# A change to a kernel

A Trainium2 kernel in raw Bass. Each change is traced through the code before it is run; then its result is given, and at the end why.

## The inputs

From the reference program:

~~~python
D_MODEL = 1024
BATCH = 1
SEQ = 256
DEPTH = 2
GRID_W = 64
CTX_LEN = 256
N_BRANCH = 3
BRANCH_W = 1024
Q_BLOCK = 128
EPS = 1e-6
ROPE_BASE = 10000.0
NEG_INF = -1e30
MLA_HEADS = 8
MLA_NOPE = 64
MLA_ROPE = 32
MLA_V = 128
MLA_Q_RANK = 384
MLA_KV_RANK = 256
DIFF_HEADS = 8
DIFF_HD = 64
DIFF_V = 2 * DIFF_HD
SWA_HEADS = 16
SWA_KV_HEADS = 4
SWA_GROUP = SWA_HEADS // SWA_KV_HEADS
SWA_HD = 64
WINDOW = 128
IN_SPLITS = (MLA_Q_RANK, MLA_KV_RANK, MLA_ROPE,
             DIFF_HEADS * 2 * DIFF_HD, DIFF_HEADS * 2 * DIFF_HD, DIFF_HEADS * DIFF_V,
             SWA_HEADS * SWA_HD, SWA_KV_HEADS * SWA_HD, SWA_KV_HEADS * SWA_HD,
             N_BRANCH * BRANCH_W, N_BRANCH * D_MODEL)
D_IN = sum(IN_SPLITS)
DEPTH_2 = 4
N_MIXERS = 3
CHUNK = 128
A_WIDTH = 2 * D_MODEL
A_GROUPS = 8
A_GROUP_DIM = A_WIDTH // A_GROUPS
HEAD_DIM = 128
B_HEADS = D_MODEL // HEAD_DIM
B_PATTERNS = ((128, 1), (512, 4), (2048, 16))
N_B_GROUPS = len(B_PATTERNS)
B_WIDTH = B_HEADS * HEAD_DIM
def setup_inputs(seed=0):
    out = dict(first_inputs(seed))
    for name, value in second_inputs(seed + 1).items():
        if name != "x":
            out[name + "_2"] = value
    return out
def setup_inputs(seed=0):
    import zlib
    import numpy as np
    out = dict(_drawn_inputs(seed))
    spreads = {}
    factors = {'b_mod': 3.304,
     'norm_g': 3.666,
     'mla_q_norm': 8.0,
     'mla_kv_norm': 8.0,
     'diff_subln': 6.383,
     'swa_sink': 8.0,
     'b_q_gain_2': 5.345,
     'b_k_gain_2': 6.35}
    for name, (base, spread) in spreads.items():
        noise = np.random.default_rng([zlib.crc32(name.encode()), seed]).standard_normal(out[name].shape)
        drawn = base * np.exp(spread * noise) if base else spread * noise
        out[name] = __import__('jax').numpy.asarray(drawn.astype(out[name].dtype))
    for name, factor in factors.items():
        out[name] = (out[name] * factor).astype(out[name].dtype)
    return out
~~~

## The kernel

This version passes the check below. Parts that the changes do not touch are left out, as marked.

~~~python
import math
from contextlib import ExitStack
import concourse.bass as bass
import numpy as np
from concourse import mybir
F32 = mybir.dt.float32
F32R = mybir.dt.float32r
ALU = mybir.AluOpType
ACT = mybir.ActivationFunctionType
AX_X = mybir.AxisListType.X
P = 128
D = 1024
KD = D // P
CTX_TILES = (0, 1)
LAT_TILES = (2, 3)
ALL_TILES = CTX_TILES + LAT_TILES
EPS = 1e-6
NEG = -1e30
QR, KVR, ROT, NOPE, MV, MH = 384, 256, 32, 64, 128, 8
MQ = NOPE + ROT
DH, DHD = 8, 64
# ... lines 22 to 28 stand in the diff
RAW_SLOTS = 5
PART_SLOTS = 4
KT = 2
LAG = 3
# ... lines 33 to 39 stand in the diff
VEC2 = {"b_s": 0, "c_scale": 16, "b_q": 32, "b_k": 35}
NVEC2 = 38
class Signals:
    def __init__(self, nc, ctx, known):
        self.nc, self.ctx, self.known = nc, ctx, known
        self.sems, self.count, self.seen = {}, {}, {}
    def sem(self, name):
        if name not in self.sems:
            self.sems[name] = self.ctx.enter_context(self.nc.semaphore(name))
        return self.sems[name]
    def up(self, name, key=None):
        self.count[name] = self.count.get(name, 0) + 1
        self.seen[name, key] = (name, self.count[name])
        return self.sem(name), 1
# ... lines 54 to 57 left out
    def at(self, name, key=None):
        if not self.known:
            return self.sem(name), 1
        other, value = self.known[name, key]
        if other == "emptied":
            return self.emptied(value)
        return self.sem(other), value
# ... lines 65 to 70 left out
    def filled(self, key):
        b, n = self.bank(key)
        return self.sem(f"bank{b}_filled"), n
    def emptied(self, key):
        b, n = self.bank(key)
        return self.sem(f"bank{b}_emptied"), n
    def empties(self, key):
        return self.sem(f"bank{self.bank(key)[0]}_emptied"), 1
class Unit:
    def __init__(self, kind, key, tiles, left, src, rows, col, width, **more):
        self.kind, self.key, self.tiles, self.left, self.width = kind, key, tiles, left, width
        kt = rows // P
        self.chunks = [(src, k, min(KT, kt - k), col, width) for k in range(0, kt, KT)]
        self.kt = kt
        self.more = more
        self.first = None
def plan():
    steps, chunks = [], []
    def gemm(*args, **more):
        u = Unit(*args, **more)
        u.first = len(chunks)
        chunks.extend(u.chunks)
        u.last = len(chunks) - 1
        steps.append(("gemm", u, None))
        modulation_due()
        return u
    def with_turn(before):
        n = max(n for n, step in enumerate(steps) if step[0] == "gemm")
        steps[n] = ("gemm", steps[n][1], before)
    owed = []
    def modulation_due():
        while owed:
            steps.append(("modulation",) + owed.pop(0))
# ... lines 104 to 116 stand in the diff
        else:
            steps.append(("norm", l, ALL_TILES))
# ... lines 119 to 127 stand in the diff
        mod(l, 4 if l == 0 else 5)
        steps.append(("mla_norm", l, "q", qt))
# ... lines 130 to 158 left out
        for name, col, tiles in (("dq", OFF_DQ, qt), ("dk", OFF_DK, ALL_TILES)):
# ... lines 160 to 187 left out
    for i in range(4):
# ... lines 189 to 228 left out
        else:
# ... lines 230 to 239 left out
            for q in range(2):
                if q:
                    steps.append(("mask_spatial", 3))
                gemm("add", ("x2", i, q), LAT_TILES, ("wide", i), ("c_w_out_2", j), 2048, 512 * q, 512, j=q)
            steps.append(("spatial", 3))
    steps.append(("store",))
    return steps, chunks
# ... lines 247 to 254 stand in the diff
    return CTX_TILES if t in CTX_TILES else ALL_TILES
def qk_parts(u):
# ... lines 257 to 261 left out
def program(nc, dram, out, known):
    ctx = ExitStack()
    with ctx:
        S = Signals(nc, ctx, known)
        steps, chunks = plan()
        units = [s[1] for s in steps if s[0] == "gemm"]
        top = [(nc.sbuf_base + 63) // 64 * 64]
        def place(name, shape, dt=F32, at=None):
            size = 4 * int(np.prod(shape[1:]))
            where = top[0] if at is None else at
            if at is None:
                top[0] += (size + 31) // 32 * 32
            return nc.alloc_sbuf_tensor_at(name, shape, dt, offset=where)
        X_AT = top[0]
        X = place("x", [P, 4, D])
        H_AT = top[0]
        HH = place("h_high", [P, KD, 512], F32R)
        HL = place("h_low", [P, KD, 512], F32R)
        RAW = place("w_raw", [P, RAW_SLOTS, KT, 512])
# ... lines 281 to 286 left out
        R = top[0]
        K16 = 16384
        top[0] += 5 * K16
        QT = place("q_turned", [P, 8, 512], at=R)
        KTT = place("k_turned", [P, 8, 512], at=R + K16)
        V = place("v", [P, 4, D], at=R + 2 * K16)
        Y = place("y", [P, 4, D], at=R + 3 * K16)
# ... lines 294 to 296 left out
        MC = place("mla_c", [P, 4, QR + KVR + ROT], at=R + 3 * K16 + 20480)
        CH = place("c_high", [P, 5, 512], F32R, at=R + 3 * K16)
        CL = place("c_low", [P, 5, 512], F32R, at=R + 3 * K16 + 10240)
        XN = place("x_normed", [P, 4, D], at=R + 3 * K16)
        G = place("g", [P, 4, D], at=R + 2 * K16)
# ... lines 302 to 305 left out
        WIDEH = place("wide_high", [P, 16, 256], F32R, at=R + 2 * K16)
        WIDEL = place("wide_low", [P, 16, 256], F32R, at=R + 3 * K16)
# ... lines 308 to 310 left out
        QTB = place("b_q_turned", [P, NBG, BH, 256], at=R)
        KTB = place("b_k_turned", [P, NBG, BH, 256], at=R + 24576)
# ... lines 313 to 316 left out
        FNORM = place("final_norm_row", [P, D], at=X_AT + 4096)
# ... lines 318 to 320 left out
        IDENT = place("ident", [P, P])
        ONES = place("ones", [P, P])
        CSH = place("rope_hd", [P, 2, 2, 64])
        CSM = place("rope_mla", [P, 2, 2, 32])
        CSB = place("rope_b", [P, 2, 2, 32])
# ... lines 326 to 334 stand in the diff
        LAMV = place("lam_rows", [P, 2, 4, 64], at=R)
        LAMP = place("lam_products", [P, 2, 2, 64], at=R + 2048)
# ... lines 337 to 340 left out
        NM = place("neg_max", [P, 8, 2])
        LS = place("row_sums", [P, 2, 2, 16])
        ES = place("sink_exp", [P, 2, 16])
        RL = place("row_inverse", [P, 2, 2, 16])
        CC = place("map_ratio", [P, 4, 2])
# ... lines 346 to 352 stand in the diff
        POOL = {"wide": (0, 1, 2, 3), "turn": (4, 5), "out": (6, 7), "turn4": (4, 5, 6, 7)}
        def stage(n):
            return STG[:, 512 * (n % 4):512 * (n % 4) + 512]
        def spare(n):
            return STG[:, 2048 + 512 * (n % 2):2560 + 512 * (n % 2)]
        def ps(key):
            return banks[S.bank(key)[0]]
# ... lines 360 to 407 left out
        def chunk_src(c):
            (src, k, kt, col, width) = chunks[c]
            w = dram[src[0]]
            for i in src[1:]:
                w = w[i]
            return w[P * k:P * (k + kt), col:col + width].rearrange("(k p) n -> p k n", p=P)
        block = ctx.enter_context(nc.Block())
# ... lines 415 to 444 stand in the diff
                sp.dma_start(out[0, P * (t - 2):P * (t - 2) + P, :], X[:, t, :]).then_inc(S.sem("stored"), 16)
            sp.wait_ge(S.sem("stored"), 32)
        @block.gpsimd
        def _(pool):
            nc.gpsimd.memset(ONES[:, :], 1.0).then_inc(*S.up("ones"))
            def load(dst, src, name):
                pool.dma_start(dst, src).then_inc(S.sem(name), 16)
            for l in range(2):
                for n, name in enumerate(("diff_lq1", "diff_lk1", "diff_lq2", "diff_lk2")):
                    load(LAMV[:, l, n, :], dram[name][l:l + 1, :].to_broadcast([P, 64]), "small_landed")
                load(SINK[:, l, :], dram["swa_sink"][l:l + 1, :].to_broadcast([P, SH]), "small_landed")
            for n in range(2):
                load(CSH[:, n, :, :], dram["k_rope_hd"][n].rearrange("(t p) f -> p t f", p=P), "tables_landed")
# ... lines 458 to 464 stand in the diff
                    load(BGROW[:, n, g, :], dram[name][0, g:g + 1, 0:ROT].to_broadcast([P, ROT]), "b_mask_landed")
            load(FNORM[:, :], dram["final_norm"].unsqueeze(0).to_broadcast([P, D]), "b_mask_landed")
# ... lines 467 to 470 left out
            pool.wait_ge(*S.filled(("turn", "y", 1, 3, KD - 1)))
# ... lines 472 to 485 left out
        def _(pe):
# ... lines 487 to 499 left out
            def once(event):
                sem, value = event
                if (str(sem), value) not in waited:
                    waited.add((str(sem), value))
                    pe.wait_ge(sem, value)
            def gemm(u, turned):
                open_banks = {}
                for n, (src, k0, kt, col, width) in enumerate(u.chunks):
                    c = u.first + n
                    pe.wait_ge(*S.at("w_low", c))
                    slot = c % PART_SLOTS
                    for t in u.tiles:
                        if n == 0:
                            open_banks[t] = take("wide", (u.key, t))
                        b = open_banks[t]
                        for kk in range(kt):
                            k = k0 + kk
                            once(left_ready(u.left, k))
                            high, low = left_high_low(u.left, k, t)
                            o = banks[b][0:4 if u.left[0] == "cond" else P, 0:width]
                            wh, wl = WH[:, slot, kk, 0:width], WL[:, slot, kk, 0:width]
                            if low is None:
                                pe.matmul(o, high, wh, start=(k == 0), stop=False)
                                mm = pe.matmul(o, high, wl, start=False, stop=(k == u.kt - 1))
                                continue
                            pe.matmul(o, high, wh, start=(k == 0), stop=False)
                            pe.matmul(o, high, wl, start=False, stop=False)
                            mm = pe.matmul(o, low, wh, start=False, stop=(k == u.kt - 1))
                        if n == len(u.chunks) - 1:
                            mm.then_inc(*fills(b))
                            if t == u.tiles[-1]:
                                S.same("w_used", c, f"bank{b}_filled")
                        elif t == u.tiles[-1]:
                            mm.then_inc(*S.up("w_used", c))
                if turned:
                    turn_qk(turned)
            def turn(key, parts, pool="turn"):
                b = take(pool, key)
                for src, col in parts:
                    p, m = src.shape
# ... lines 540 to 551 stand in the diff
                once(S.emptied((("mod", l, j), 0)))
                turn(("turn", "mod", l, j), [(MODROW[:, P * f:P * f + P], 4 * f) for f in range(4)])
            def norm(l, tiles):
                pass
# ... lines 556 to 567 stand in the diff
            def mla_norm(l, part, tiles):
                pass
# ... lines 570 to 572 left out
                    turn(("turn", "c", l, k), [(MC[:, t, P * k:P * k + P], P * t) for t in tiles], "turn4")
            def turn_qk(u):
                width, pieces = qk_parts(u)
# ... lines 576 to 591 left out
            def attend(l, r, qt):
# ... lines 593 to 596 left out
                for i in range(len(todo) + LAG + 1):
# ... lines 598 to 615 left out
                    if i >= LAG + 1:
                        n_item = i - LAG - 1
                        t, h = todo[n_item]
                        g, gn = h // GROUP[r], h % GROUP[r]
# ... lines 620 to 626 stand in the diff
                            mm = pe.matmul(banks[open_bank][:, width * gn:width * gn + width],
                                           pt[:, P * n:P * n + P], V[:, kt, vcol:vcol + width],
# ... lines 629 to 762 left out
        def _(act):
            prepared = [0]
# ... lines 765 to 770 stand in the diff
            def prepare(upto):
                while prepared[0] < min(upto, len(chunks)):
                    c = prepared[0]
                    _, _, kt, _, width = chunks[c]
                    act.wait_ge(S.sem(f"w_landed{c % RAW_SLOTS}"), 16 * (c // RAW_SLOTS + 1))
                    if c >= PART_SLOTS:
                        act.wait_ge(*S.at("w_used", c - PART_SLOTS))
                    nc.scalar.activation(WH[:, c % PART_SLOTS, 0:kt, 0:width], RAW[:, c % RAW_SLOTS, 0:kt, 0:width],
                                         ACT.Copy).then_inc(*S.up("w_high", c))
                    prepared[0] += 1
# ... lines 781 to 786 left out
            def gemm(u, turned):
                prepare(u.last + PART_SLOTS)
                for n, t in enumerate(u.tiles):
                    take_out(u, t)
                    if turned:
                        turn_piece(turned, n)
                if turned:
                    for n in range(len(u.tiles), len(turned.tiles)):
                        turn_piece(turned, n)
# ... lines 796 to 802 left out
            def take_out(u, t):
                w = u.width
                for key in ((u.key, t),):
                    src = ps(key)
# ... lines 807 to 812 stand in the diff
                        if j == 1 and t == u.tiles[-1]:
                            last.then_inc(*S.up("squares", 1 if l == 0 else "final"))
# ... lines 815 to 822 left out
                    act.wait_ge(*S.filled(key))
# ... lines 824 to 892 left out
                    elif u.kind == "b_z":
                        j = u.more["j"]
                        nc.scalar.activation(YB[:, t - 2, 512 * j:512 * j + 512], src[:, :],
                                             ACT.Sigmoid, **x_scale(u, t)).then_inc(*S.up("b_sigmoid", key))
# ... lines 897 to 900 left out
                    elif u.kind == "c_z":
                        j = u.more["j"]
                        nc.scalar.activation(YC[:, t - 2, 512 * j:512 * j + 512], src[:, :],
                                             ACT.Sigmoid, **x_scale(u, t)).then_inc(*S.up("c_sigmoid", key))
            def vectors():
                for n, (dst, rows) in enumerate(((VCOL, NVEC), (VCOL2, NVEC2))):
# ... lines 907 to 915 stand in the diff
                act.wait_ge(*S.at("lam_sums"))
                link(nc.scalar.activation(LAMS[:, :, :], LAMS[:, :, :], ACT.Exp))
                S.same("lam_exp", None, "scalar_step")
            def modulation(l, j):
                pass
            def norm(l, tiles):
                for t in tiles if l != 1 else ():
# ... lines 923 to 929 stand in the diff
                    junk = XN[:, t, :] if l == 0 else JUNK[:, t - 2, :]
                    last = nc.scalar.activation(junk, X[:, t, :], ACT.Square, accum_out=STAT[:, 0, t:t + 1])
                if l != 1:
                    last.then_inc(*S.up("squares", l))
                act.wait_ge(*S.at("variance", l))
                a, b = tiles[0], tiles[-1] + 1
                nc.scalar.activation(STAT[:, 1, a:b], STAT[:, 1, a:b], ACT.Sqrt).then_inc(*S.up("deviation", l))
            def turn_h(l):
                for k in range(KD):
                    key = ("turn", "h", l, k)
# ... lines 940 to 950 stand in the diff
                act.wait_ge(*S.filled(key))
                if scale is None:
                    ins = nc.scalar.activation(dst, src, ACT.Copy)
                else:
                    ins = nc.scalar.activation(dst, src, ACT.Identity, scale=scale)
                ins.then_inc(*S.up("turned_high", key))
            def turn_h2(i):
                for k in range(0, KD, 2):
                    key = ("turn", "h2", i, k // 2)
                    act.wait_ge(*S.filled(key))
                    for q in range(2):
                        col = VEC["gain2"] + KD * i + k + q
                        last = nc.scalar.activation(HH[:, k + q, 0:256], ps(key)[:, 256 * q:256 * q + 256],
                                                    ACT.Identity, scale=VCOL[:, col:col + 1])
# ... lines 965 to 970 stand in the diff
                                                accum_out=STAT[:, 0, at + t:at + t + 1])
                    link(last)
                S.same("c_squares", (l, part), "scalar_step")
                act.wait_ge(*S.at("c_variance", (l, part)))
                nc.scalar.activation(STAT[:, 1, at + tiles[0]:at + 4], STAT[:, 1, at + tiles[0]:at + 4],
                                     ACT.Sqrt).then_inc(*S.up("c_deviation", (l, part)))
            def turn_c(l, part, tiles):
                for k in C_PIECES[part]:
                    key = ("turn", "c", l, k)
                    col = VEC["q_norm"] + 3 * l + k if k < 3 else VEC["kv_norm"] + 2 * l + k - 3
# ... lines 981 to 984 left out
            def turn_piece(u, n):
                width, pieces = qk_parts(u)
                for t in u.tiles[n:n + 1]:
# ... lines 988 to 996 left out
                    elif u.kind == "mla_kv":
                        j = u.more["j"]
                        ins = nc.scalar.copy(KTT[0:MQ, 2 * j:2 * j + 2, cols], src)
                    elif u.kind == "swa_k":
                        ins = nc.scalar.copy(KTT[:, 0:4, cols], src)
                    else:
                        j = u.more["j"]
                        if u.more["name"] == "dk":
                            ins = nc.scalar.copy(KTT[:, 4 * j:4 * j + 4, cols], src)
                        else:
                            ins = nc.scalar.mul(QT[:, 4 * j:4 * j + 4, cols], src, SCALE[1])
# ... lines 1008 to 1013 stand in the diff
                    if i < len(todo):
                        t, h = todo[i]
                        nk = P * len(key_tiles(t))
                        if i >= 4:
                            act.wait_ge(*S.filled(("pt", l, r, *todo[i - 4])))
                        for m in range(MAPS[r]):
                            key = ("s", l, r, t, h, m)
                            dst = stage(i) if m == 0 else take_spare()
# ... lines 1022 to 1026 left out
                        if r == 2:
                            nc.scalar.activation(ES[:, t % 2, h:h + 1], SINK[:, l, h:h + 1], ACT.Exp,
                                                 bias=NM[:, i % 8, 0:1]).then_inc(*S.up("sink_exp", (l, t, h)))
                    if i >= LAG and (r == 1 or (i - LAG) % 2):
                        turned(l, r, todo, i - LAG)
            def turned(l, r, todo, n):
# ... lines 1033 to 1035 left out
                if n >= 2:
                    act.wait_ge(*S.at("pt_used", (l, r, n - 2)))
                act.wait_ge(*S.filled(key))
# ... lines 1039 to 1044 stand in the diff
                    last = nc.scalar.activation(G[:, t, :], Y[:, t, :], ACT.Square)
                    last.then_inc(*S.up("head_squares", (l, t)))
                act.wait_ge(*S.at("head_variance", l))
                nc.scalar.activation(STAT[:, 1, 8 * qt[0]:32], STAT[:, 1, 8 * qt[0]:32],
                                     ACT.Sqrt).then_inc(*S.up("head_deviation", l))
            def turn_y(l, r, qt):
                a = P * qt[0]
                for k in range(KD):
                    key = ("turn", "y", l, r, k)
                    col = VEC["subln"] + l
# ... lines 1055 to 1077 left out
            def turn_wide(i, q):
                for h in range(2):
                    k = 4 * q + 2 * h
                    key = ("turn", "wide", i, k // 2)
                    if i == 2:
                        act.wait_ge(*S.filled(key))
                        for n in range(2):
                            col = VEC2["c_scale"] + k + n
                            last = nc.scalar.activation(WIDEH[:, k + n, :], ps(key)[:, 256 * n:256 * n + 256],
                                                        ACT.Identity, scale=VCOL2[:, col:col + 1])
                        last.then_inc(*S.up("turned_high", key))
# ... lines 1089 to 1094 stand in the diff
                    if i < len(todo):
                        t, h = todo[i]
# ... lines 1097 to 1134 left out
        def _(dve):
# ... lines 1136 to 1143 left out
            def prepare(upto):
                while prepared[0] < min(upto, len(chunks)):
                    c = prepared[0]
                    _, _, kt, _, width = chunks[c]
                    dve.wait_ge(*S.at("w_high", c))
                    s, r = c % PART_SLOTS, c % RAW_SLOTS
                    v.tensor_tensor(WL[:, s, 0:kt, 0:width], RAW[:, r, 0:kt, 0:width],
                                    WH[:, s, 0:kt, 0:width].bitcast(F32), ALU.subtract).then_inc(*S.up("w_low", c))
                    prepared[0] += 1
# ... lines 1153 to 1175 left out
            def gemm(u, turned):
                prepare(u.last + PART_SLOTS)
                for n, t in enumerate(u.tiles):
                    take_out(u, t)
                    if turned:
                        turn_piece(turned, n)
                if turned:
                    for n in range(len(u.tiles), len(turned.tiles)):
                        turn_piece(turned, n)
            def take_out(u, t):
                for key in ((u.key, t),):
# ... lines 1187 to 1228 left out
                        v.tensor_tensor(y, y, sg, ALU.mult).then_inc(*S.up("spare_read", key))
                        S.same(name, k2, "spare_read")
                    elif kind == "branch":
# ... lines 1232 to 1237 left out
                        else:
                            v.tensor_tensor(RT[:, :], src[:, :], G[:, t, cols], ALU.mult).then_inc(*S.empties(key))
# ... lines 1240 to 1242 left out
                    elif kind == "update":
                        l = u.more["l"]
                        s = 0 if t in CTX_TILES else 1
                        dve.wait_ge(*S.filled(key))
                        dve.wait_ge(*S.emptied(("gate", l, s, j)))
                        v.tensor_tensor(RT[:, :], src[:, :], GATE[:, s, cols], ALU.mult).then_inc(*S.empties(key))
# ... lines 1249 to 1254 stand in the diff
                        S.emptying("x_updated", (2 + u.key[1], t, j), key)
                    elif kind == "a_v":
                        spares[0] += 1
                        dve.wait_ge(*S.emptied(key))
                        v.memset(CC[:, 0, 0:1], 0.0).then_inc(*S.up("spare_read", key))
                        dve.wait_ge(*S.at("spare_read", key))
                    elif kind == "b_qk":
                        n = stage_no[key]
                        which, g = u.more["which"], u.more["g"]
# ... lines 1264 to 1291 left out
            def rope_in_place(x, n, width, cos, sin, key):
                half = width // 2
# ... lines 1294 to 1298 left out
                v.tensor_tensor(turned[:, :, 0:half], x[:, :, half:width], sa, ALU.mult)
                v.tensor_tensor(turned[:, :, half:width], x[:, :, 0:half], sb_, ALU.mult)
                link(v.tensor_tensor(scaled, x, cos.unsqueeze(1).to_broadcast([P, n, width]), ALU.mult))
# ... lines 1302 to 1313 stand in the diff
                                ALU.subtract).then_inc(*S.up("cond_split"))
            def small():
                dve.wait_ge(S.sem("small_landed"), 16 * 10)
                link(v.tensor_tensor(LAMP[:, :, :, :], LAMV[:, :, 0::2, :], LAMV[:, :, 1::2, :], ALU.mult))
                v.tensor_reduce(LAMS[:, :, :], LAMP[:, :, :, :], AX_X, ALU.add).then_inc(*S.up("lam_sums"))
# ... lines 1319 to 1328 left out
            def modulation(l, j):
# ... lines 1330 to 1339 left out
                if all((l, q) in modulated for q in range(4)) and ("h", l) not in modulated:
                    modulated.add(("h", l))
                    g = VCOL[:, VEC["norm_g"] + KD * l:VEC["norm_g"] + KD * l + KD].unsqueeze(2).to_broadcast([P, KD, 2])
                    v.scalar_tensor_tensor(out=HA[:, l, :, :], in0=MODV[:, l, KD:2 * KD, :], scalar=1.0, in1=g,
                                           op0=ALU.add, op1=ALU.mult).then_inc(*S.up("h_affine", l))
            def deviation(l, tiles):
# ... lines 1346 to 1349 left out
                v.tensor_scalar(STAT[:, 1, a:b], STAT[:, 0, a:b], 1.0 / D, EPS, ALU.mult,
                                ALU.add).then_inc(*S.up("variance", l))
                dve.wait_ge(*S.at("deviation", l))
                link(v.reciprocal(STAT[:, 2, a:b], STAT[:, 1, a:b]))
# ... lines 1354 to 1373 stand in the diff
                    dve.wait_ge(*S.at("turned_high", key))
                    for q in range(2):
                        col = VEC["gain2"] + KD * i + k + q
                        ins = v.scalar_tensor_tensor(out=HL[:, k + q, 0:256], in0=ps(key)[:, 256 * q:256 * q + 256],
                                                     scalar=VCOL[:, col:col + 1], in1=HH[:, k + q, 0:256].bitcast(F32),
                                                     op0=ALU.mult, op1=ALU.subtract)
                    ins.then_inc(*S.empties(key))
            def mla_norm(l, part, tiles):
                _, cols, at = C_PART[part]
# ... lines 1383 to 1465 left out
            def outputs(l, r, t, g):
# ... lines 1467 to 1470 left out
                dve.wait_ge(*S.filled(key))
                sums = LS[:, t % 2, 0, hs]
                if r == 2:
                    dve.wait_ge(*S.at("sink_exp", (l, t, n * g + n - 1)))
# ... lines 1475 to 1482 stand in the diff
            def head_norm(l, qt):
                a = 8 * qt[0]
# ... lines 1485 to 1489 left out
                v.tensor_scalar(STAT[:, 1, a:32], STAT[:, 0, a:32], 1.0 / P, EPS, ALU.mult,
                                ALU.add).then_inc(*S.up("head_variance", l))
# ... lines 1492 to 1497 left out
            def turn_y(l, r, qt):
                a = P * qt[0]
                for k in range(KD):
                    key = ("turn", "y", l, r, k)
                    col = VEC["subln"] + l
                    low(key, YL[:, k, a:512], ps(key)[:, a:512], YH[:, k, a:512],
                        scale=VCOL[:, col:col + 1] if r == 1 else None)
            def gates(l, kinds):
                for s in kinds:
                    for j in range(2):
                        st = stage(2 * s + j)
                        for q in range(4):
                            f = 2 * KD + 4 * j + q
                            ins = v.tensor_scalar(st[:, P * q:P * q + P], IDENT[:, :], MODV[:, l, f, s:s + 1], None, ALU.mult)
                        ins.then_inc(*S.up("diag", (l, s, j)))
# ... lines 1513 to 1521 stand in the diff
                dve.wait_ge(S.sem("spatial_landed"), 32 if i == 0 else 48)
                v.tensor_tensor(WS[:, :, :], WS[:, :, :], TRIL.unsqueeze(1).to_broadcast([P, 8, P]),
                                ALU.mult).then_inc(*S.up("ws_masked", i))
                dve.wait_ge(*S.at("ws_masked", i))
            def a_norm(i):
                link(v.tensor_reduce(STAT[:, 2, 0:2], STAT[:, 0, 0:8].rearrange("p (t q) -> p t q", t=2), AX_X, ALU.add))
                v.tensor_scalar(STAT[:, 1, 0:2], STAT[:, 2, 0:2], 1.0 / 2048, EPS, ALU.mult,
                                ALU.add).then_inc(*S.up("a_variance", i))
# ... lines 1530 to 1664 left out
        dram = {name[3:-5]: nc.dram_tensor(name, a.shape, F32, kind="ExternalInput").ap() for name, a in arrays.items()}
        out = nc.dram_tensor("out_0_dram", (1, 256, D), F32, kind="ExternalOutput").ap()
        return nc, program(nc, dram, out, known)
    _, known = built(None)
    nc, _ = built(known)
    r = _run(nc, [arrays], core_ids=[0])
    return r.results[0]["out_0_dram"]
~~~

## The check

Each version is built for the chip and then run in the instruction-level simulator with its race detector on. The run must end, and the outputs must be finite and agree with the reference within bounds. A version can fail by a data race, a semaphore race, a deadlock, NaN or inf, wrong values, a read of memory that it has not written, or a refusal by the build. The simulator fills memory that was never written with NaN and refuses most reads of bytes that still belong to an earlier tile.

## Change 1, to the kernel above

~~~diff
--- before.py
+++ after.py
@@ -22,7 +22,7 @@
 SH, SG, SD = 16, 4, 64
 OFF_QC, OFF_KV, OFF_DQ, OFF_DK, OFF_DV = 0, 384, 672, 1696, 2720
 OFF_SQ, OFF_SKV, OFF_Z, OFF_GM = 3744, 4768, 5280, 8352
-SKV = 256
+SKV = SG * SD
 BH = 8
 NBG = 3
 POOLS = (2, 4, 8, 16)
@@ -33,7 +33,7 @@
 VEC = {}
 _at = 0
 for _name, _rows in (("b_mod", 48), ("norm_g", 16), ("q_norm", 6), ("kv_norm", 4), ("subln", 2),
-                     ("c_ctx", 8), ("c", 8), ("gain2", 32)):
+                     ("gain2", 32)):
     VEC[_name] = _at
     _at += _rows
 NVEC = _at
@@ -104,13 +104,13 @@
     def mod(l, j):
         gemm("mod", ("mod", l, j), (0,), ("cond",), ("w_mod", l), D, 512 * j, 512)
         owed.append((l, j))
-    steps.append(("vectors",))
     steps.append(("condition",))
     for l in (0, 1):
         qt = ALL_TILES if l == 0 else LAT_TILES
         w_in = ("w_in", l)
         if l == 0:
             mod(0, 0)
+            steps.append(("vectors",))
             steps.append(("norm", l, ALL_TILES))
             for j in range(1, 4):
                 mod(0, j)
@@ -119,9 +119,9 @@
             mod(1, 4)
         modulation_due()
         steps.append(("turn_h", l))
+        gemm("mla_c", ("kvc", l), ALL_TILES, ("h", l), w_in, D, OFF_KV, KVR + ROT, off=QR)
         if l == 0:
             steps.append(("small",))
-        gemm("mla_c", ("kvc", l), ALL_TILES, ("h", l), w_in, D, OFF_KV, KVR + ROT, off=QR)
         steps.append(("mla_norm", l, "kv", ALL_TILES))
         gemm("mla_c", ("qc", l), qt, ("h", l), w_in, D, OFF_QC, QR, off=0)
         steps.append(("turn_c", l, "kv", ALL_TILES))
@@ -247,8 +247,8 @@
 HEADS = {0: MH, 1: DH, 2: SH}
 C_PART = {"q": ("qc", slice(0, QR), 0), "kv": ("kvc", slice(QR, QR + KVR), 4)}
 C_PIECES = {"q": range(0, 3), "kv": range(3, 5)}
-GROUP = {0: 4, 1: 4, 2: 8}
-VALUE = {0: MV, 1: 2 * DHD, 2: SD}
+GROUP = {0: 4, 1: 4, 2: 4}
+VALUE = {0: MV, 1: 2 * DHD, 2: 2 * SD}
 SCALE = {0: MQ ** -0.5, 1: DHD ** -0.5, 2: SD ** -0.5, 3: P ** -0.5}
 MAPS = {0: 1, 1: 2, 2: 1}
 def key_tiles(t):
@@ -326,9 +326,11 @@
         SMASK = place("swa_mask", [P, 2, P])
         VCOL = place("vec_cols", [P, NVEC])
         VCOL2 = place("vec2_cols", [P, NVEC2])
+        CCOL = place("cond_cols", [P, 2 * KD])
         COND = place("cond", [P, KD, 2])
         CONDHL = place("cond_high_low", [P, KD, 4], F32R)
         SIGC = place("cond_sigmoid", [P, KD, 2])
+        UNUSED = place("table_results", [P, 32])
         MODV = place("mod_cols", [P, 2, 24, 2])
         HA = place("h_scale", [P, 2, KD, 2])
         KR = place("k_rot", [P, 4, ROT])
@@ -346,7 +348,7 @@
         RSTD = place("x_rstd", [P, 2])
         STAT = place("stats", [P, 3, 32])
         BST = place("b_stats", [P, 4, 3, 4])
-        ROWS = place("vec_rows", [P, 2, P], at=R + 4 * K16)
+        ROWS = place("vec_rows", [P, 3, P], at=R + 4 * K16)
         TRIL = SMASK[:, 0, :]
         assert top[0] <= nc.sbuf_usable_end, (top[0], nc.sbuf_usable_end)
         banks = [ctx.enter_context(nc.psum_tensor(f"bank{b}", [P, 512], F32)) for b in range(8)]
@@ -415,30 +417,35 @@
         @block.sync
         def _(sp):
             def rows(name, src, at, count, which):
-                sp.dma_start(ROWS[at:at + count, which, :], src).then_inc(S.sem("rows_landed"), 16)
+                landed = "cond_landed" if which == 2 else "rows_landed"
+                sp.dma_start(ROWS[at:at + count, which, :], src).then_inc(S.sem(landed), 16)
+            def weights(c):
+                if c >= RAW_SLOTS:
+                    sp.wait_ge(*S.at("w_low", c - RAW_SLOTS))
+                _, _, kt, _, width = chunks[c]
+                sp.dma_start(RAW[:, c % RAW_SLOTS, 0:kt, 0:width],
+                             chunk_src(c)).then_inc(S.sem(f"w_landed{c % RAW_SLOTS}"), 16)
+            rows("c_ctx", dram["c_ctx"].rearrange("(k p) -> k p", p=P), 0, KD, 2)
+            rows("c", dram["c"].rearrange("a (k p) -> (a k) p", p=P), KD, KD, 2)
+            sp.dma_start(IDENT[:, :], dram["k_ident"]).then_inc(S.sem("ident_landed"), 16)
+            for c in range(4):
+                weights(c)
             rows("b_mod", dram["b_mod"].rearrange("l (k p) -> (l k) p", p=P), VEC["b_mod"], 48, 0)
             rows("norm_g", dram["norm_g"].rearrange("l (k p) -> (l k) p", p=P), VEC["norm_g"], 16, 0)
             rows("q_norm", dram["mla_q_norm"].rearrange("l (k p) -> (l k) p", p=P), VEC["q_norm"], 6, 0)
             rows("kv_norm", dram["mla_kv_norm"].rearrange("l (k p) -> (l k) p", p=P), VEC["kv_norm"], 4, 0)
             rows("subln", dram["diff_subln"], VEC["subln"], 2, 0)
-            rows("c_ctx", dram["c_ctx"].rearrange("(k p) -> k p", p=P), VEC["c_ctx"], 8, 0)
-            rows("c", dram["c"].rearrange("a (k p) -> (a k) p", p=P), VEC["c"], 8, 0)
             rows("gain2", dram["norm_gain_2"].rearrange("l (k p) -> (l k) p", p=P), VEC["gain2"], 32, 0)
             rows("b_s", dram["a_b_s_2"].rearrange("l g p -> (l g) p"), VEC2["b_s"], 16, 1)
             rows("c_scale", dram["c_scale_2"].rearrange("l (k p) -> (l k) p", p=P), VEC2["c_scale"], 16, 1)
             rows("b_q", dram["b_q_gain_2"].rearrange("l g p -> (l g) p"), VEC2["b_q"], 3, 1)
             rows("b_k", dram["b_k_gain_2"].rearrange("l g p -> (l g) p"), VEC2["b_k"], 3, 1)
-            sp.dma_start(IDENT[:, :], dram["k_ident"]).then_inc(S.sem("ident_landed"), 16)
-            for c, (src, k, kt, col, width) in enumerate(chunks):
-                if c >= RAW_SLOTS:
-                    sp.wait_ge(*S.at("w_low", c - RAW_SLOTS))
-                sp.dma_start(RAW[:, c % RAW_SLOTS, 0:kt, 0:width],
-                             chunk_src(c)).then_inc(S.sem(f"w_landed{c % RAW_SLOTS}"), 16)
-                if c == 3:
-                    for t in ALL_TILES:
-                        x = dram["ctx"] if t in CTX_TILES else dram["x"]
-                        sp.dma_start(X[:, t, :], x[0, P * (t % 2):P * (t % 2) + P, :]).then_inc(
-                            S.sem(f"x{t}_landed"), 16)
+            for t in ALL_TILES:
+                x = dram["ctx"] if t in CTX_TILES else dram["x"]
+                sp.dma_start(X[:, t, :], x[0, P * (t % 2):P * (t % 2) + P, :]).then_inc(S.sem(f"x{t}_landed"), 16)
+                weights(4 + t)
+            for c in range(8, len(chunks)):
+                weights(c)
             for t in LAT_TILES:
                 for j in range(2):
                     sp.wait_ge(*S.at("x_updated", (5, t, j)))
@@ -458,7 +465,7 @@
                 load(CSM[:, n, :, :], dram["k_rope_mla"][n].rearrange("(t p) f -> p t f", p=P), "tables_landed")
                 load(CSB[:, n, :, :], dram["k_rope_b"][n].rearrange("(t p) f -> p t f", p=P), "tables_landed")
             load(SMASK[:, :, :], dram["k_swa_mask"].rearrange("t p f -> p t f"), "tables_landed")
-            pool.wait_ge(*S.at("normed", (1, 1)))
+            pool.wait_ge(*S.at("normed", (1, 1, 1)))
             load(BMASK[:, :, :], dram["k_b_mask"].rearrange("g p f -> p g f"), "b_mask_landed")
             for n, name in enumerate(("b_q_gain_2", "b_k_gain_2")):
                 for g in range(NBG):
@@ -540,12 +547,13 @@
                     mm = pe.transpose(banks[b][0:m, col:col + p], src, IDENT[0:p, 0:p])
                 mm.then_inc(*fills(b))
             def vectors():
-                pe.wait_ge(S.sem("rows_landed"), 16 * 12)
-                pe.wait_ge(S.sem("ident_landed"), 16)
+                pe.wait_ge(S.sem("rows_landed"), 16 * 10)
                 turn(("vec", 0), [(ROWS[0:NVEC, 0, :], 0)])
                 turn(("vec", 1), [(ROWS[0:NVEC2, 1, :], 0)])
             def condition():
-                pass
+                pe.wait_ge(S.sem("cond_landed"), 32)
+                pe.wait_ge(S.sem("ident_landed"), 16)
+                turn("cond", [(ROWS[0:2 * KD, 2, :], 0)])
             def small():
                 pass
             def modulation(l, j):
@@ -556,12 +564,12 @@
             def turn_h(l):
                 for k in range(KD):
                     for t in ALL_TILES:
-                        once(S.at("normed", (l, t)))
+                        once(S.at("normed", (l, t, k // 4)))
                     turn(("turn", "h", l, k), [(XN[:, t, P * k:P * k + P], P * t) for t in ALL_TILES], "turn4")
             def turn_h2(i):
                 for k in range(0, KD, 2):
                     for t in LAT_TILES:
-                        once(S.at("x_final", t) if i == 0 else S.at("x_updated", (1 + i, t, k // 4)))
+                        once(S.at("x_final", (t, k // 4)) if i == 0 else S.at("x_updated", (1 + i, t, k // 4)))
                     turn(("turn", "h2", i, k // 2),
                          [(X[:, t, P * kk:P * kk + P], 256 * (kk - k) + P * (t - 2))
                           for kk in (k, k + 1) for t in LAT_TILES], "turn4")
@@ -620,7 +628,7 @@
                         if gn == 0:
                             open_bank = take("out", ("o", l, r, t, g))
                         pe.wait_ge(*S.emptied(("pt", l, r, t, h)))
-                        vcol = h * width if r < 2 else (h // 4) * width
+                        vcol = h * width if r < 2 else (h // 8) * width
                         kts = key_tiles(t)
                         pt = PTS[:, 512 * (n_item % 2):512 * (n_item % 2) + 512]
                         for n, kt in enumerate(kts):
@@ -765,6 +773,11 @@
             spares = [0]
             known_rstd = set()
             mods = []
+            tables = [0]
+            def load_table(func):
+                n = tables[0]
+                tables[0] += 1
+                nc.scalar.activation(UNUSED[:, n:n + 1], IDENT[:, 0:1], func)
             def link(ins):
                 ins.then_inc(*S.up("scalar_step"))
                 act.wait_ge(*S.nth("scalar_step", S.count["scalar_step"]))
@@ -807,6 +820,9 @@
                     if u.kind == "update":
                         l, j = u.more["l"], u.more["j"]
                         cols = slice(512 * j, 512 * j + 512)
+                        if j == 1 and t == u.tiles[-1]:
+                            prepare(u.last + PART_SLOTS + 1)
+                            load_table(ACT.Sqrt)
                         act.wait_ge(*S.at("x_updated", (l, t, j)))
                         last = nc.scalar.activation(XN[:, t, cols], X[:, t, cols], ACT.Square,
                                                     accum_out=STAT[:, 0, 4 * j + t:4 * j + t + 1])
@@ -907,9 +923,10 @@
                     act.wait_ge(*S.filled(("vec", n)))
                     nc.scalar.copy(dst[:, :], ps(("vec", n))[:, 0:rows]).then_inc(*S.empties(("vec", n)))
             def condition():
-                act.wait_ge(*S.emptied(("vec", 0)))
-                src = VCOL[:, VEC["c_ctx"]:VEC["c_ctx"] + 16].rearrange("p (s k) -> p k s", s=2)
-                nc.scalar.activation(SIGC[:, :, :], src, ACT.Sigmoid).then_inc(*S.up("cond_sigmoid"))
+                act.wait_ge(*S.filled("cond"))
+                nc.scalar.copy(CCOL[:, :], ps("cond")[:, 0:2 * KD])
+                src = ps("cond")[:, 0:2 * KD].rearrange("p (s k) -> p k s", s=2)
+                nc.scalar.activation(SIGC[:, :, :], src, ACT.Sigmoid).then_inc(*S.empties("cond"))
                 act.wait_ge(*S.at("cond"))
                 nc.scalar.activation(CONDHL[:, :, 0:2], COND[:, :, :], ACT.Copy).then_inc(*S.up("cond_high"))
             def small():
@@ -923,7 +940,7 @@
                     if l == 0:
                         act.wait_ge(S.sem(f"x{t}_landed"), 16)
                     elif l == 2:
-                        act.wait_ge(*S.at("x_final", t))
+                        act.wait_ge(*S.at("x_final", (t, 1)))
                     else:
                         for j in range(2):
                             act.wait_ge(*S.at("x_updated", (l - 1, t, j)))
@@ -940,11 +957,13 @@
                     if k == 0:
                         act.wait_ge(*S.at("h_affine", l))
                     dst = take_spare()
-                    act.wait_ge(*S.filled(key))
-                    for s in range(2):
-                        last = nc.scalar.activation(dst[:, 256 * s:256 * s + 256], ps(key)[:, 256 * s:256 * s + 256],
-                                                    ACT.Identity, scale=HA[:, l, k, s:s + 1], bias=MODV[:, l, k, s:s + 1])
-                    last.then_inc(*S.empties(key))
+                    if k % 2 == 0:
+                        act.wait_ge(*S.filled(key))
+                        for s in range(2):
+                            last = nc.scalar.activation(dst[:, 256 * s:256 * s + 256],
+                                                        ps(key)[:, 256 * s:256 * s + 256], ACT.Identity,
+                                                        scale=HA[:, l, k, s:s + 1], bias=MODV[:, l, k, s:s + 1])
+                        last.then_inc(*S.empties(key))
                     act.wait_ge(*S.emptied(key))
                     nc.scalar.activation(HH[:, k, :], dst, ACT.Copy).then_inc(*S.up("turned_high", key))
             def high(key, dst, src, scale=None):
@@ -965,6 +984,7 @@
                     last.then_inc(*S.up("turned_high", key))
             def mla_norm(l, part, tiles):
                 unit, cols, at = C_PART[part]
+                load_table(ACT.Sqrt)
                 for t in tiles:
                     act.wait_ge(*S.emptied(((unit, l), t)))
                     last = nc.scalar.activation(PTS[:, cols], MC[:, t, cols], ACT.Square,
@@ -1008,6 +1028,7 @@
                     ins.then_inc(*S.empties(key))
             def attend(l, r, qt):
                 todo = items(l, r, qt)
+                load_table(ACT.Exp)
                 for i in range(len(todo) + LAG):
                     if i == LAG + 1:
                         prepare(by_key[("z", l, r, 0)].first + PART_SLOTS)
@@ -1039,6 +1060,7 @@
                 nc.scalar.copy(PTS[:, 512 * (n % 2):512 * (n % 2) + nk], ps(key)[:, 0:nk]).then_inc(*S.empties(key))
             def head_norm(l, qt):
                 act.wait_ge(*S.filled(("o", l, 1, qt[-1], 1)))
+                load_table(ACT.Sqrt)
                 for t in qt:
                     for g in range(2):
                         act.wait_ge(*S.emptied(("o", l, 1, t, g)))
@@ -1089,6 +1111,7 @@
                     else:
                         high(key, WIDEH[:, k:k + 2, :], ps(key)[:, :].rearrange("p (k c) -> p k c", k=2))
             def b_attend():
+                load_table(ACT.Exp)
                 prepare(by_key[("x2", 1, 0)].first + PART_SLOTS)
                 todo = [(t, h) for t in LAT_TILES for h in range(BH)]
                 for i in range(len(todo) + 2):
@@ -1249,6 +1272,8 @@
                         dve.wait_ge(*S.emptied(key))
                         link(v.tensor_tensor(X[:, t, cols], X[:, t, cols], RT[:, :], ALU.add))
                         S.same("x_updated", (l, t, j), "vector_step")
+                        if j == 1 and t == u.tiles[-1]:
+                            prepare(u.last + PART_SLOTS + 1)
                     elif kind == "add":
                         dve.wait_ge(*S.filled(key))
                         v.tensor_tensor(X[:, t, cols], X[:, t, cols], src[:, :], ALU.add).then_inc(*S.empties(key))
@@ -1302,12 +1327,12 @@
                 v.tensor_tensor(x, turned, scaled, ALU.add).then_inc(*S.up("staged", key))
                 dve.wait_ge(*S.at("staged", key))
             def vectors():
-                pass
-            def condition():
+                dve.wait_ge(*S.emptied(("vec", 0)))
                 dve.wait_ge(*S.emptied(("vec", 1)))
                 v.memset(VCOL2[0:ROT, VEC2["b_q"]:NVEC2], 1.0).then_inc(*S.up("b_gain_cols"))
-                dve.wait_ge(*S.at("cond_sigmoid"))
-                src = VCOL[:, VEC["c_ctx"]:VEC["c_ctx"] + 16].rearrange("p (s k) -> p k s", s=2)
+            def condition():
+                dve.wait_ge(*S.emptied("cond"))
+                src = CCOL[:, :].rearrange("p (s k) -> p k s", s=2)
                 v.tensor_tensor(COND[:, :, :], src, SIGC[:, :, :], ALU.mult).then_inc(*S.up("cond"))
                 dve.wait_ge(*S.at("cond_high"))
                 v.tensor_tensor(CONDHL[:, :, 2:4], COND[:, :, :], CONDHL[:, :, 0:2].bitcast(F32),
@@ -1354,20 +1379,34 @@
             def norm(l, tiles):
                 deviation(l, tiles)
                 if l < 2:
-                    for t in tiles:
-                        v.tensor_scalar(XN[:, t, :], X[:, t, :], STAT[:, 2, t:t + 1], None,
-                                        ALU.mult).then_inc(*S.up("normed", (l, t)))
+                    for half in range(2):
+                        cols = slice(512 * half, 512 * half + 512)
+                        for t in tiles:
+                            v.tensor_scalar(XN[:, t, cols], X[:, t, cols], STAT[:, 2, t:t + 1], None,
+                                            ALU.mult).then_inc(*S.up("normed", (l, t, half)))
                 else:
                     v.tensor_copy(RSTD[:, :], STAT[:, 2, 2:4]).then_inc(*S.up("rstd", l))
                     dve.wait_ge(*S.at("rstd", l))
             def turn_h(l):
+                def affine(k):
+                    key = ("turn", "h", l, k)
+                    n = spares[0] + k
+                    if n >= 2 and k >= 2:
+                        dve.wait_ge(*S.at("spare_read", ("turn", "h", l, k - 2)))
+                    dve.wait_ge(*S.filled(key))
+                    for s in range(2):
+                        ins = v.tensor_scalar(spare(n)[:, 256 * s:256 * s + 256], ps(key)[:, 256 * s:256 * s + 256],
+                                              HA[:, l, k, s:s + 1], MODV[:, l, k, s:s + 1], ALU.mult, ALU.add)
+                    ins.then_inc(*S.empties(key))
+                affine(1)
                 for k in range(KD):
                     key = ("turn", "h", l, k)
-                    t = spare(spares[0])
-                    spares[0] += 1
                     dve.wait_ge(*S.at("turned_high", key))
-                    v.tensor_tensor(HL[:, k, :], t, HH[:, k, :].bitcast(F32),
+                    v.tensor_tensor(HL[:, k, :], spare(spares[0] + k), HH[:, k, :].bitcast(F32),
                                     ALU.subtract).then_inc(*S.up("spare_read", key))
+                    if k % 2 and k + 2 < KD:
+                        affine(k + 2)
+                spares[0] += KD
             def turn_h2(i):
                 for k in range(0, KD, 2):
                     key = ("turn", "h2", i, k // 2)
@@ -1475,8 +1514,11 @@
                     link(v.tensor_tensor(RL[:, t % 2, 1, hs], sums, ES[:, t % 2, hs], ALU.add))
                     sums = RL[:, t % 2, 1, hs]
                 link(v.reciprocal(RL[:, t % 2, 0, hs], sums))
-                v.tensor_tensor(Y[:, t, 512 * g:512 * g + 512].rearrange("p (h f) -> p h f", h=n),
-                                ps(key)[:, :].rearrange("p (h f) -> p h f", h=n),
+                src = ps(key)[:, :].rearrange("p (h f) -> p h f", h=n)
+                if r == 2:
+                    w = SD
+                    src = src[:, :, w * (g % 2):w * (g % 2) + w]
+                v.tensor_tensor(Y[:, t, n * w * g:n * w * (g + 1)].rearrange("p (h f) -> p h f", h=n), src,
                                 RL[:, t % 2, 0, hs].unsqueeze(2).to_broadcast([P, n, w]),
                                 ALU.mult).then_inc(*S.empties(key))
                 dve.wait_ge(*S.emptied(key))
@@ -1513,9 +1555,12 @@
             def final_norm():
                 deviation("final", LAT_TILES)
                 dve.wait_ge(S.sem("b_mask_landed"), 16 * 8)
-                for t in LAT_TILES:
-                    v.scalar_tensor_tensor(out=X[:, t, :], in0=X[:, t, :], scalar=STAT[:, 2, t:t + 1], in1=FNORM[:, :],
-                                           op0=ALU.mult, op1=ALU.mult).then_inc(*S.up("x_final", t))
+                for half in range(2):
+                    cols = slice(512 * half, 512 * half + 512)
+                    for t in LAT_TILES:
+                        v.scalar_tensor_tensor(out=X[:, t, cols], in0=X[:, t, cols], scalar=STAT[:, 2, t:t + 1],
+                                               in1=FNORM[:, cols], op0=ALU.mult,
+                                               op1=ALU.mult).then_inc(*S.up("x_final", (t, half)))
             def spatial(i):
                 pass
             def mask_spatial(i):
~~~

### Trace

1. The diff, in order.
- `SKV = SG * SD` is still 256. `VEC` drops c_ctx and c, so NVEC goes from 124 to 108.
- Plan: `vectors` moves behind `mod(0, 0)`; `small` moves behind the kvc gemm.
- Branch 2: `GROUP` 4, `VALUE` 128, `vcol`, and the `outputs` slices.
- SBUF: new `CCOL` and `UNUSED`; `ROWS` gains a third plane.
- Sync queue: condition rows, ident and four weight chunks come first; new semaphore `cond_landed`; X loads interleave with chunks 4 to 7.
- `normed` and `x_final` are split in halves, in the pool, PE and ACT waits and in the DVE instructions that increment them.
- PE and ACT condition path goes through a PSUM bank keyed "cond".
- ACT `load_table`; an earlier `prepare` in "update" on ACT and DVE.
- `turn_h`: odd k has its affine done by DVE (PSUM to spare, reading `HA` and `MODV`).

2. Row counts. Plane 0 has six loads (b_mod, norm_g, q_norm, kv_norm, subln, gain2) and plane 1 has four, so `16 * 10` is the full count. Rows sum to 48+16+6+4+2+32 = 108, within 128 partitions. `cond_landed` gets two loads, 32. Both waits are for the total, so no partial DMA count can satisfy them.

3. Sync order. Chunks 0 to 3 use RAW slots 0 to 3 with no wait. Then X0, chunk 4, X1, chunk 5 (waits w_low 0), X2, chunk 6 (waits w_low 1), X3, chunk 7 (waits w_low 2). Can this lock? w_low 0 to 2 need only w_landed and w_high for slots without an earlier user, after `condition`. `condition` needs only `cond_landed` and `ident_landed`, both issued first. PE `vectors` waits on rows issued before any blocking wait. There is no cycle.

4. Condition. PE fills "cond" from ROWS plane 2, 16 rows, giving a [128,16] result. ACT waits `filled("cond")`, copies to `CCOL`, then the Sigmoid increments `empties`. DVE waits `emptied("cond")`, then reads `CCOL` and `SIGC`. The copy is ahead of the incrementing instruction on ACT's strict FIFO queue. The rearrange `(s k) -> k s` matches c_ctx in columns 0..7 and c in 8..15. ROWS ends at R+4*K16+1536; MC starts at R+4*K16+4096 and XN ends at R+4*K16, so neither touches it. CL overlaps ROWS but is filled by `turn_c`, far later.

5. `vectors`. VCOL's first DVE user among the modulations is modulation (0,0), queued by the gemm of mod(0,1), behind `vectors`. DVE now waits `emptied(("vec", 0))` and `emptied(("vec", 1))` there. Every VCOL row is in place before its use.

6. Branch 2 arithmetic. For h=0..7 vcol=0, for h=8..15 vcol=128. The kv head is h//4, so group g=h//4 sits in half g%2 of the 128-column pair. Group 3: columns 128..255 of V, half 1, hence kv head 3. Four heads of 128 fill one 512-column bank. Y columns are 4*64*g = 256g, and for r of 0 or 1 still 512g. The sink index `n * g + n - 1` is 3, 7, 11, 15. Correct.

7. Halved keys. The pool waits `normed (1,1,1)`; DVE issues half 0 of all tiles, then half 1 of tiles 0 and 1, so X tile 1 (where FNORM lands, X_AT+4096) has been read in full. PE waits half k//4 for each k, matching columns 128k. `x_final (t, 1)` for ACT follows half 0 on the same DVE queue; `turn_h2` waits half k//4. These close.

8. `load_table`. It reads IDENT; the first ACT use follows `filled("cond")`, after PE waited `ident_landed`. Uses are mla_norm 4, attend 6, head_norm and update a few, b_attend 1, all below the 32 columns of UNUSED. Sqrt and Exp of 0 or 1 are finite.

9. Early `prepare` in "update". The bound `u.last + 5` adds chunk u.last+4, whose part slot was chunk u.last's. ACT waits w_used of u.last, which is the fill of the last tile's bank, and the DVE results that it needs, w_low of chunk u.last-1 through the RAW slot among them, are issued earlier on DVE. DVE issues its own after the X addition. No cycle.

10. `turn_h` spare slots, l=0, spares 0. DVE affine(1) writes spare(1); ACT writes spare(0) for k=0. ACT k=1 waits `emptied(key)`, copies spare(1) to HH, increments `turned_high`. DVE k=1 waits that, subtracts, then affine(3) waits `spare_read` of k=1 and overwrites spare(1). ACT's read of it was covered by `turned_high`. Middle: affine(5) needs fill 5, whose bank needs k=1 emptied, already done. Last: affine(7) at k=5; none at k=7. Both counters advance by 8. For l=1, affine(1) has no spare wait, but `deviation` ran `link(v.reciprocal(...))` after earlier DVE readers of the slot, which orders them.

11. `turn_h` scalars. Formerly only ACT read HA here, behind `if k == 0: act.wait_ge(*S.at("h_affine", l))`. Now DVE reads `HA[:, l, k, s:s + 1]` as a pointer scalar. Who orders that read after the write? For l=0 the plan is mod(0,1), mod(0,2), mod(0,3), `modulation_due()`, `turn_h`. A gemm flushes `owed` before appending its own entry, so modulation (0,3) is emitted directly before `turn_h`. There all four q become modulated, and the final DVE instruction is `v.scalar_tensor_tensor(out=HA[:, l, :, :], ...).then_inc(*S.up("h_affine", l))`. The function ends there with no wait.

12. What stands between it and affine(1)? n=1 and k=1, so the `spare_read` wait is skipped. Only `dve.wait_ge(*S.filled(key))` for ("turn","h",0,1) remains. PE's printed waits for that fill are on `normed (0,t,0)`, produced by DVE in the norm step before the mods. A bank reuse after ("turn","mod",0,3) would prove at most that DVE emptied that bank, and that bank holds the modulation columns that feed MODV, which the HA instruction reads; it does not prove HA is finished. ACT's `h_affine` wait orders ACT only, and DVE waits for no ACT result before affine(1).

13. Does the DVE's order suffice? The Trainium skill's VectorE page says the DRAIN does not make a same-engine read after a write safe: a per-partition scalar made by the preceding op was read stale in every trial, and a semaphore or one intervening DVE op each remove this. HA goes straight from one DVE instruction to the scalar operand of the next, with nothing between but a sequencer wait on an unrelated event. The kernel's own `link` on `reciprocal(STAT...)` before `STAT[:, 2, t:t + 1]` is used as a scalar is the kind of wait missing here. affine(3) and later follow `turned_high`, which descends from ACT's `h_affine` wait at k=0, so only affine(1) is exposed. For l=1, the place where HA is written is partly in left-out lines, so nothing is claimed.

14. Weighing. Steps 2 to 10 close. Step 12 leaves an unordered write and read of HA[:, 0, 1, :], on every schedule, in the first layer. No cycle, bad address or illegal operand precedes it: PSUM input, two fp32 pointer scalars and an SBUF output are legal on DVE. The forecast is a data race reported on the HA buffer between two DVE instructions; if the detector let it through, values would probably be right in a sequential simulation.

Verdict before the run: it fails with a data race (chance of passing: 10 in 100).

### Result

The version failed with a data race.

~~~text
RaceCondition: Single-core race (core 0)
READ(h_scale_103) without proper synchronization with prior op WRITE(h_scale_103) which is DVE instruction #41, but this READ is only synchronized with DVE instructions through #40.
Prior Instruction I-20411 : DVE TensorScalarPtr wait:S[bank4_emptied]>=4 out=[dt.float32@h_scale_103_set:[[32, 128], [1, 16]]] in=[dt.float32@mod_cols_102_set+16:[[96, 128], [1, 16]], 1, dt.float32@vec_cols_95_set+48:[[108, 128], [1, 8], [0, 2]]] op0=AluOpType.add reverse0=False op1=AluOpType.mult reverse1=False apply_transpose=False is_tensor_scalar_addr=False is_scalar_tensor_tensor=True is_tensor_tensor_scan=False negate_second_output=False  update:S[h_affine]++1
Current Instruction I-20413 : DVE TensorScalarPtr wait:S[bank5_filled]>=4 out=[dt.float32@stage_55_set+2560:[[3072, 128], [1, 256]]] in=[dt.float32@bank5_set:[[512, 128], [1, 256]], dt.float32@h_scale_103_set+2:[[32, 128], [1, 1]], dt.float32@mod_cols_102_set+2:[[96, 128], [1, 1]]] op0=AluOpType.mult reverse0=False op1=AluOpType.add reverse1=False apply_transpose=False is_tensor_scalar_addr=False is_scalar_tensor_tensor=False is_tensor_tensor_scan=False negate_second_output=False 
~~~

## Trying a fix

Steps 11 to 13 found this: `affine(1)` reads `h_scale` at offset 2, `HA[:, 0, 1, 0]`, after DVE instruction #41 wrote it. Its `bank5_filled` wait orders DVE only through #40. The missing piece is a DVE wait on `h_affine`, placed before `affine(1)` for both layers.

~~~diff
--- before.py
+++ after.py
@@ -1399,4 +1399,5 @@
                                               HA[:, l, k, s:s + 1], MODV[:, l, k, s:s + 1], ALU.mult, ALU.add)
                     ins.then_inc(*S.empties(key))
+                dve.wait_ge(*S.at("h_affine", l))
                 affine(1)
                 for k in range(KD):
~~~

The wait counts the increment of the instruction that wrote HA, so the scalar read is ordered after it. That writer is earlier on the same queue, so no cycle arises, and the wait adds no count or space. The remaining risk is a second fault that this one hid, likely in left-out lines that use spare slots or the smaller head groups of branch 2. Chance of passing: 77 in 100.

The patched version passed the check.

The run confirms that the wait on `h_affine` cures the reported race and that no second fault which the check can see lay behind it; the patched version was not run on a chip. Nothing of the change is given up: `affine(1)` stays on DVE and waits only for a value that it reads. The forecast's remaining risk was a guess at left-out lines, and the run did not bear it out.

## Why change 1 failed

The deciding rule is the one that the Trainium skill's VectorE page gives: the DRAIN does not make a same-engine read after a write safe, and a `[P,1]` scalar made by the previous op was read stale. Before the change only ACT read `HA` here, behind its own `act.wait_ge(*S.at("h_affine", l))`. The chip can be harmed too, in `affine(1)`, unless the wait for the bank happens to last long enough (not run).

The trace in hindsight. The forecast before the first run was right and by the real cause. Steps 11 to 13 decided it, and they hold. Recounted: NVEC 124 to 108, ten row loads, `ROWS` 1536 bytes, and chunk u.last+4 as the extra prepared chunk. Step 13 rightly left layer 1 open, since its plan lines are partly left out; the added wait covers both layers. The patched version settles for this check the doubts closed in steps 2 to 10, but nothing about a chip.

To carry over. When work moves to another engine, list every operand it reads, per-partition scalars included, and find the wait or the explicit drain on the new engine that orders the read after each writer, either directly or through a later result of the same or another engine, as `turned_high` does for `affine(3)`. The old engine's wait alone does not carry over, and having the writer on the same VectorE queue does not replace it.
